# Expert token lists: loading and refilling of the per-slot index tiles moved from the scalar and sync queues to the gpsimd queue

A Trainium2 kernel in raw Bass, reviewed for correctness before it was run.

## The reference

~~~python
import math
import jax, jax.numpy as jnp
from jax import lax
import numpy as np
D_MODEL = 1024
BATCH = 1
SEQ = 1024
DEPTH = 1
EPS = 1e-6
MEM_LEN = 256
SSM_WIDTH = D_MODEL // 2
SSM_GROUP = 16
SSM_GROUPS = SSM_WIDTH // SSM_GROUP
SSM_STATE = 64
SGU_WIDTH = D_MODEL // 2
SGU_HEADS = 4
SGU_HEAD_DIM = SGU_WIDTH // SGU_HEADS
CHUNK = 128
XA_HEADS = 4
XA_HEAD_DIM = 128
XA_WIDTH = XA_HEADS * XA_HEAD_DIM
N_BRANCHES = 3
BRANCH_WIDTH = 512
IN_COLS = SSM_WIDTH + 2 * SGU_WIDTH + XA_WIDTH
N_GROUPS = 8
EXPERTS_PER_GROUP = 8
N_EXPERTS = N_GROUPS * EXPERTS_PER_GROUP
TOP_K = 2
D_FF_EXPERT = D_MODEL // 2
MOE_BLOCK = 128
kernel_name = "hybrid_s5_gmlp_memxattn_hmoe"
def rmsnorm(x, g):
    xf = x.astype(jnp.float32)
    y = xf * lax.rsqrt(jnp.mean(xf * xf, axis=-1, keepdims=True) + EPS)
    return (y * g.astype(jnp.float32)).astype(x.dtype)
def s5_ssm(u, lam_re, lam_im, log_dt, b_re, b_im, c_re, c_im, d_skip):
    f32 = jnp.float32
    bsz, s, _ = u.shape
    uf = u.astype(f32).reshape(bsz, s, SSM_GROUPS, SSM_GROUP)
    lam = lax.complex(lam_re.astype(f32), lam_im.astype(f32))
    dt = jnp.exp(log_dt.astype(f32))[:, None]
    lam_bar = jnp.exp(lam * dt)
    b = lax.complex(b_re.astype(f32), b_im.astype(f32))
    b_bar = ((lam_bar - 1.0) / lam)[..., None] * b
    bu = lax.complex(jnp.einsum('bsgh,gph->bsgp', uf, jnp.real(b_bar)),
                     jnp.einsum('bsgh,gph->bsgp', uf, jnp.imag(b_bar)))
    a = jnp.broadcast_to(lam_bar, bu.shape)
    def combine(left, right):
        a_l, x_l = left
        a_r, x_r = right
        return a_r * a_l, a_r * x_l + x_r
    _, states = lax.associative_scan(combine, (a, bu), axis=1)
    y = (jnp.einsum('bsgp,ghp->bsgh', jnp.real(states), c_re.astype(f32))
         - jnp.einsum('bsgp,ghp->bsgh', jnp.imag(states), c_im.astype(f32)))
    y = y + d_skip.astype(f32).reshape(SSM_GROUPS, SSM_GROUP) * uf
    return y.reshape(bsz, s, SSM_WIDTH).astype(u.dtype)
def spatial_gating(u, v, g_sgu, w_spatial, b_spatial):
    bsz, s, _ = v.shape
    v = rmsnorm(v, g_sgu)
    vc = v.reshape(bsz, s // CHUNK, CHUNK, SGU_HEADS, SGU_HEAD_DIM)
    mask = jnp.tril(jnp.ones((CHUNK, CHUNK), dtype=bool))
    w = jnp.where(mask, w_spatial, jnp.zeros_like(w_spatial))
    sv = jnp.einsum('hts,bcshd->bcthd', w, vc) + b_spatial.T[None, None, :, :, None]
    return u * sv.reshape(bsz, s, SGU_WIDTH)
def memory_cross_attention(q, mem_n, w_kv):
    bsz, s, _ = q.shape
    k, v = jnp.split(mem_n @ w_kv, 2, axis=-1)
    qh = q.reshape(bsz, s, XA_HEADS, XA_HEAD_DIM)
    kh = k.reshape(bsz, -1, XA_HEADS, XA_HEAD_DIM)
    vh = v.reshape(bsz, -1, XA_HEADS, XA_HEAD_DIM)
    scores = jnp.einsum('bshd,bmhd->bhsm', qh, kh).astype(jnp.float32) * (XA_HEAD_DIM ** -0.5)
    p = jax.nn.softmax(scores, axis=-1).astype(vh.dtype)
    o = jnp.einsum('bhsm,bmhd->bshd', p, vh)
    return o.reshape(bsz, s, XA_WIDTH)
def hybrid_mixer(h, mem, g_mix, g_mem, w_in, w_gate, b_gate, lam_re, lam_im, log_dt,
                 b_re, b_im, c_re, c_im, d_skip, w_glu, b_glu, g_sgu, w_spatial, b_spatial,
                 w_kv, w_branch, w_out):
    bsz, s, d = h.shape
    n = rmsnorm(h, g_mix)
    proj = n @ w_in
    x_ssm = proj[..., :SSM_WIDTH]
    uv = jax.nn.gelu(proj[..., SSM_WIDTH:SSM_WIDTH + 2 * SGU_WIDTH])
    q = proj[..., SSM_WIDTH + 2 * SGU_WIDTH:]
    y_s = jax.nn.gelu(s5_ssm(x_ssm, lam_re, lam_im, log_dt, b_re, b_im, c_re, c_im, d_skip))
    glu_a, glu_b = jnp.split(y_s @ w_glu + b_glu, 2, axis=-1)
    y_a = glu_a * jax.nn.sigmoid(glu_b)
    u, v = jnp.split(uv, 2, axis=-1)
    y_b = spatial_gating(u, v, g_sgu, w_spatial, b_spatial)
    y_c = memory_cross_attention(q, rmsnorm(mem, g_mem), w_kv)
    ys = jnp.stack([y_a, y_b, y_c], axis=2)
    br = jnp.einsum('bsic,icd->bsid', ys, w_branch)
    gates = jax.nn.sigmoid(n @ w_gate + b_gate).reshape(bsz, s, N_BRANCHES, d)
    merged = jnp.sum(gates * br, axis=2)
    return merged @ w_out
def hierarchical_moe(x, w_group, b_group, w_router, b_router, w1, w3, w2):
    bsz, s, d = x.shape
    t = bsz * s
    xf = x.reshape(t, d)
    group_logits = (xf @ w_group).astype(jnp.float32) + b_group.astype(jnp.float32)
    group_probs = jax.nn.softmax(group_logits, axis=-1)
    g_idx = jnp.argmax(group_logits, axis=-1)
    g_w = jnp.take_along_axis(group_probs, g_idx[:, None], axis=-1)[:, 0]
    all_logits = ((xf @ w_router).astype(jnp.float32) + b_router.astype(jnp.float32))
    all_logits = all_logits.reshape(t, N_GROUPS, EXPERTS_PER_GROUP)
    e_logits = jnp.take_along_axis(all_logits, g_idx[:, None, None], axis=1)[:, 0]
    top_vals, top_loc = lax.top_k(e_logits, TOP_K)
    e_w = jax.nn.softmax(top_vals, axis=-1)
    expert_ids = g_idx[:, None] * EXPERTS_PER_GROUP + top_loc
    weights = g_w[:, None] * e_w
    flat_e = expert_ids.reshape(-1)
    flat_tok = jnp.repeat(jnp.arange(t), TOP_K)
    flat_w = weights.reshape(-1)
    order = jnp.argsort(flat_e)
    sorted_e = flat_e[order]
    sorted_tok = flat_tok[order]
    sorted_w = flat_w[order]
    counts = jnp.bincount(flat_e, length=N_EXPERTS)
    padded = (counts + MOE_BLOCK - 1) // MOE_BLOCK * MOE_BLOCK
    start = jnp.cumsum(counts) - counts
    block_end = jnp.cumsum(padded)
    pstart = block_end - padded
    dest = pstart[sorted_e] + (jnp.arange(t * TOP_K) - start[sorted_e])
    n_blocks = -(-(t * TOP_K) // MOE_BLOCK) + N_EXPERTS
    buf = jnp.zeros((n_blocks * MOE_BLOCK, d), x.dtype).at[dest].set(xf[sorted_tok])
    block_expert = jnp.searchsorted(block_end, jnp.arange(n_blocks) * MOE_BLOCK, side='right')
    block_expert = jnp.minimum(block_expert, N_EXPERTS - 1)
    def expert_block(args):
        xb, e = args
        return (jax.nn.silu(xb @ w1[e]) * (xb @ w3[e])) @ w2[e]
    yb = lax.map(expert_block, (buf.reshape(n_blocks, MOE_BLOCK, d), block_expert))
    y_sorted = yb.reshape(-1, d)[dest] * sorted_w[:, None].astype(x.dtype)
    y = jnp.zeros((t, d), x.dtype).at[sorted_tok].add(y_sorted)
    return y.reshape(bsz, s, d)
def setup_inputs(seed: int = 0) -> dict:
    key = jax.random.key(seed)
    ks = iter(jax.random.split(key, 32))
    L = DEPTH
    f32 = jnp.float32
    def nrm(shape, scale):
        return jax.random.normal(next(ks), shape, f32) * scale
    def gain(shape):
        return 1.0 + nrm(shape, 0.01)
    x = nrm((BATCH, SEQ, D_MODEL), 1.0)
    mem = nrm((BATCH, MEM_LEN, D_MODEL), 1.0)
    g_mix = gain((L, D_MODEL))
    g_mem = gain((L, D_MODEL))
    w_in = nrm((L, D_MODEL, IN_COLS), D_MODEL ** -0.5)
    w_gate = nrm((L, D_MODEL, N_BRANCHES * D_MODEL), D_MODEL ** -0.5)
    b_gate = nrm((L, N_BRANCHES * D_MODEL), 0.01)
    lam_re = -0.5 + nrm((L, SSM_GROUPS, SSM_STATE), 0.01)
    lam_im = (jnp.pi * jnp.arange(SSM_STATE, dtype=f32))[None, None, :] + nrm((L, SSM_GROUPS, SSM_STATE), 0.01)
    log_dt = jax.random.uniform(next(ks), (L, SSM_GROUPS), f32, minval=math.log(1e-3), maxval=math.log(1e-1))
    b_re = nrm((L, SSM_GROUPS, SSM_STATE, SSM_GROUP), (2 * SSM_GROUP) ** -0.5)
    b_im = nrm((L, SSM_GROUPS, SSM_STATE, SSM_GROUP), (2 * SSM_GROUP) ** -0.5)
    c_re = nrm((L, SSM_GROUPS, SSM_GROUP, SSM_STATE), (2 * SSM_STATE) ** -0.5)
    c_im = nrm((L, SSM_GROUPS, SSM_GROUP, SSM_STATE), (2 * SSM_STATE) ** -0.5)
    d_skip = nrm((L, SSM_WIDTH), 1.0)
    w_glu = nrm((L, SSM_WIDTH, 2 * SSM_WIDTH), SSM_WIDTH ** -0.5)
    b_glu = nrm((L, 2 * SSM_WIDTH), 0.01)
    g_sgu = gain((L, SGU_WIDTH))
    w_spatial = nrm((L, SGU_HEADS, CHUNK, CHUNK), 0.5 * CHUNK ** -0.5)
    b_spatial = gain((L, SGU_HEADS, CHUNK))
    w_kv = nrm((L, D_MODEL, 2 * XA_WIDTH), D_MODEL ** -0.5)
    w_branch = nrm((L, N_BRANCHES, BRANCH_WIDTH, D_MODEL), BRANCH_WIDTH ** -0.5)
    w_out = nrm((L, D_MODEL, D_MODEL), D_MODEL ** -0.5)
    g_ffn = gain((L, D_MODEL))
    w_group = nrm((L, D_MODEL, N_GROUPS), D_MODEL ** -0.5)
    b_group = nrm((L, N_GROUPS), 0.01)
    w_router = nrm((L, D_MODEL, N_EXPERTS), D_MODEL ** -0.5)
    b_router = nrm((L, N_EXPERTS), 0.01)
    w1 = nrm((L, N_EXPERTS, D_MODEL, D_FF_EXPERT), D_MODEL ** -0.5)
    w3 = nrm((L, N_EXPERTS, D_MODEL, D_FF_EXPERT), D_MODEL ** -0.5)
    w2 = nrm((L, N_EXPERTS, D_FF_EXPERT, D_MODEL), D_FF_EXPERT ** -0.5)
    g_final = gain((D_MODEL,))
    return {"x": x, "mem": mem, "g_mix": g_mix, "g_mem": g_mem, "w_in": w_in,
            "w_gate": w_gate, "b_gate": b_gate, "lam_re": lam_re, "lam_im": lam_im,
            "log_dt": log_dt, "b_re": b_re, "b_im": b_im, "c_re": c_re, "c_im": c_im,
            "d_skip": d_skip, "w_glu": w_glu, "b_glu": b_glu, "g_sgu": g_sgu,
            "w_spatial": w_spatial, "b_spatial": b_spatial, "w_kv": w_kv,
            "w_branch": w_branch, "w_out": w_out, "g_ffn": g_ffn, "w_group": w_group,
            "b_group": b_group, "w_router": w_router, "b_router": b_router,
            "w1": w1, "w3": w3, "w2": w2, "g_final": g_final}
def reference(x, mem, g_mix, g_mem, w_in, w_gate, b_gate, lam_re, lam_im, log_dt, b_re, b_im,
              c_re, c_im, d_skip, w_glu, b_glu, g_sgu, w_spatial, b_spatial, w_kv, w_branch,
              w_out, g_ffn, w_group, b_group, w_router, b_router, w1, w3, w2, g_final):
    h = x
    for l in range(DEPTH):
        h = h + hybrid_mixer(h, mem, g_mix[l], g_mem[l], w_in[l], w_gate[l], b_gate[l],
                             lam_re[l], lam_im[l], log_dt[l], b_re[l], b_im[l], c_re[l],
                             c_im[l], d_skip[l], w_glu[l], b_glu[l], g_sgu[l], w_spatial[l],
                             b_spatial[l], w_kv[l], w_branch[l], w_out[l])
        h = h + hierarchical_moe(rmsnorm(h, g_ffn[l]), w_group[l], b_group[l], w_router[l],
                                 b_router[l], w1[l], w3[l], w2[l])
    return rmsnorm(h, g_final)
_drawn_inputs = setup_inputs
def setup_inputs(seed=0):
    import zlib
    import numpy as np
    out = dict(_drawn_inputs(seed))
    spreads = {}
    factors = {'g_mix': 7.347,
     'g_mem': 8.0,
     'b_gate': 8.0,
     'lam_re': 64.0,
     'lam_im': 15.854,
     'log_dt': 26.055,
     'b_re': 30.8,
     'b_im': 15.333,
     'c_re': 20.574,
     'c_im': 24.789,
     'b_glu': 21.645,
     'g_sgu': 8.0,
     'b_spatial': 7.808,
     'g_ffn': 5.304,
     'b_group': 4.051,
     'b_router': 21.876,
     'g_final': 33.547}
    for name, (base, spread) in spreads.items():
        noise = np.random.default_rng([zlib.crc32(name.encode()), seed]).standard_normal(out[name].shape)
        drawn = base * np.exp(spread * noise) if base else spread * noise
        out[name] = __import__('jax').numpy.asarray(drawn.astype(out[name].dtype))
    for name, factor in factors.items():
        out[name] = (out[name] * factor).astype(out[name].dtype)
    return out
~~~

## The kernel before

This version passed the check below.

Parts that the change does not touch are left out, as marked.

~~~python
from contextlib import ExitStack
import math
import concourse.bass as bass
from concourse import mybir
F32 = mybir.dt.float32
I32 = mybir.dt.int32
U32 = mybir.dt.uint32
ALU = mybir.AluOpType
ACT = mybir.ActivationFunctionType
AX = mybir.AxisListType
P = 128
D = 1024
KD = D // P
T = 1024
NT = T // P
HALF = 512
MEM = 256
NM = MEM // P
W = 512
KW = W // P
HEADS = 4
G = 32
GH = 16
NP_ = 64
PAIRS = G // 2
STEP = 8
CH = T // STEP
QUADS = 4
QP = PAIRS // QUADS
NG, PER = 8, 8
E = NG * PER
FF = 512
CAP = 32
QUARTERS = P // CAP
SLOTS = 4
TURNS = E // SLOTS
COLS = T // CAP
OUTS = 4
UNITS = E + 2 * T // CAP
SLOT_UNITS = TURNS + 2 * T // CAP
FIRST = 1000
LIGHT = 8
SPREAD_OVER = E - SLOTS - LIGHT
SPREAD = 47
ROUTES = E + NG
SETS = 3 * KD // 2
PRODUCTS = 7
BLENDS = 4 * (SETS - KD // 2)
EPS = 1e-6
N_SSM, N_BIAS = 12, 6
UP_INC = 16 * 2
ANG, SIN, COS = 14, 30, 32
ROUND = 1.5 * 2 ** 23
TURN_MID = 0.0019350051879882812
TURN_LOW = 2 * math.pi - 6.28125 - TURN_MID
QK_SCALE = 128 ** -0.5
# ... lines 57 to 74 left out
def program(nc, x, mem, g_mix, g_mem, w_in, w_gate, b_gate, lam_re, lam_im, log_dt, b_re, b_im,
# ... lines 76 to 78 left out
    with ctx:
        def sb(name, shape, dt=F32):
            return ctx.enter_context(nc.sbuf_tensor(name, shape, dt))
        def sem(name):
            return ctx.enter_context(nc.semaphore(name))
        act_bank = [ctx.enter_context(nc.psum_tensor(f"act_bank{i}", [P, 512], F32)) for i in range(4)]
        dve_bank = [ctx.enter_context(nc.psum_tensor(f"dve_bank{i}", [P, 512], F32)) for i in range(4)]
# ... lines 86 to 115 left out
        choice_w = sb("choice_w", [P, 2, NT])
        spans = sb("spans", [1, 5, E], I32)
        by_expert = sb("by_expert", [E, 12])
        tokens = sb("tokens", [CAP, SLOTS, COLS], I32)
        gather_idx = sb("gather_idx", [CAP, 1], I32)
        nT = norm_store[:, :].rearrange("p (k t) -> p k t", k=KD)
# ... lines 122 to 124 left out
        XC = mid_store[:, 0:4096].rearrange("c (g n) -> c g n", g=G)
# ... lines 126 to 128 left out
        YC = unit[5][:, :].rearrange("c (s z q g h) -> c z q s g h", s=STEP, z=2, q=QUADS, g=QP)
        YC_phase = unit[5][:, :].rearrange("c (s w) -> c s w", s=STEP)
        XC_skip = mid_store[:, 0:4096].rearrange("c (z q g s h) -> c z q g s h", z=2, q=QUADS, g=QP, s=STEP)
        CO = [unit[n][:, 0:PAIRS * 9 * GH].rearrange("p (j t h) -> p j t h", j=PAIRS, t=9) for n in (4, 9)]
# ... lines 133 to 148 left out
        KT = unit[10][0:GH, :].rearrange("h (g t) -> h g t", g=G)
        prep_tmp = unit[10][:, :]
        UT = [unit[10][:, 1024 * s:1024 * (s + 1)].rearrange("p (g c) -> p g c", g=2 * QP) for s in range(2)]
# ... lines 152 to 217 left out
        FQ, DQ = FF // QUARTERS, D // QUARTERS
# ... lines 219 to 233 left out
        xf_dram = nc.dram_tensor("xf_rows", [T, D], F32, kind="Internal").ap()
        h_dram = nc.dram_tensor("h_rows", [T, D], F32, kind="Internal").ap()
        table_dram = nc.dram_tensor("expert_token_table", [E * T, 1], I32, kind="Internal").ap()
        table_of = table_dram.rearrange("(e p n) a -> e p (n a)", e=E, p=CAP)
        y_dram = nc.dram_tensor("unit_results", [UNITS * CAP, D], F32, kind="Internal").ap()
        act_filled, act_drained = sem("act_filled"), sem("act_drained")
# ... lines 240 to 268 left out
        merged, xf_made, xf_stored = sem("merged"), sem("xf_made"), [sem(f"xf_stored{s}") for s in range(2)]
        table_cleared, routed, table_filled = sem("table_cleared"), sem("routed"), sem("table_filled")
        table_blank, tile_routed, rows_picked, weighted = (
            sem("table_blank"), sem("tile_routed"), sem("rows_picked"), sem("weighted"))
        tokens_loaded = [sem(f"tokens_loaded{s}") for s in range(SLOTS)]
        units_known, order_known = sem("units_known"), sem("order_known")
        group_max, group_sum, hot_made = sem("group_max"), sem("group_sum"), sem("hot_made")
        tokens_cleared = sem("tokens_cleared")
        up_loaded = [sem(f"up_loaded{s}") for s in range(SLOTS)]
        down_loaded = [sem(f"down_loaded{s}") for s in range(SLOTS)]
        per_slot = {n: [sem(f"{n}{s}") for s in range(SLOTS)] for n in
                    ("hid_ready", "hidT_ready", "y_ready", "y_drained", "y_stored")}
        gu_made, silu_made = sem("gu_made"), sem("silu_made")
# ... lines 282 to 328 left out
        def rank_job(i):
            return job(dve_jobs, "out", 4 * i + 7 if i < NT - 2 else 4 * NT - 2 + (i - NT + 2))
        last_of = range(E - SLOTS, E)
        def in_sequence(c, shift):
            return nc.s_assert_within(c + shift, 0, UNITS - 1, skip_runtime_bounds_check_because=(
                "the units of all experts are at most UNITS"))
        def each_unit(eng, body, enter=None):
            with eng.Fori(0, TURNS) as t:
                for s in range(SLOTS):
                    at = bass.ds(t * SLOTS + s, 1)
                    first = eng.value_load(spans[0:1, 0, at], min_val=0, max_val=SLOT_UNITS)
                    end = eng.value_load(spans[0:1, 1, at], min_val=0, max_val=SLOT_UNITS)
                    shift = eng.value_load(spans[0:1, 2, at], min_val=0, max_val=2 * UNITS)
                    own = enter(s, t, first) if enter else first
                    with eng.Fori(first, end) as c:
                        body(c, s, in_sequence(c, shift), t, own)
        block = ctx.enter_context(nc.Block())
        @block.sync
        def _(sp):
# ... lines 348 to 402 left out
            def gate_weights(n):
                at = (n % 3) * D + 2 * P * (n // 3)
                sp.dma_start(w_gate_s[n % 2], w_gate[0][:, at:at + 2 * P].rearrange("(k p) c -> p k c", p=P)
                             ).then_inc(gate_loaded[n % 2], 16)
            def branch_weights(n):
                at = 2 * P * (n // 3)
                sp.dma_start(w_br_s[n % 2], w_branch[0][n % 3][:, at:at + 2 * P].rearrange("(k p) c -> p k c", p=P)
                             ).then_inc(branch_loaded[n % 2], 16)
            sp.wait_ge(act_filled, jobs_end(act_jobs, "k"))
# ... lines 412 to 427 left out
            def expert_up(w_up, s, halves=(0, 1)):
                for z in halves:
                    sp.dma_start(w13[s][:, z].rearrange("p k n -> p (k n)"),
                                 w_up[z].rearrange("e (p k) n -> p (e k n)", p=P)).then_inc(up_loaded[s], 16)
            def expert_down(w_down, s):
                sp.dma_start(w2s[s].rearrange("p k n -> p (k n)"), w_down.rearrange("e (p k) n -> p (e k n)", p=P)
                             ).then_inc(down_loaded[s], 16)
            def expert(at):
                return (w1[0][at], w3[0][at]), w2[0][at]
            sp.wait_ge(merged, BLENDS)
            for i in range(2):
                sp.dma_start(rows_in[i][:, :], x_tiles[i]).then_inc(x_loaded[i], 16)
            sp.wait_ge(product_made, PRODUCTS * SETS)
            sp.wait_ge(dve_filled, jobs_end(dve_jobs, "branches"))
            sp.dma_start(w_route[:, :, 0:NG], w_group[0].rearrange("(p k) n -> p k n", p=P)
                         ).then_inc(w_loaded["route"], 16)
            sp.dma_start(w_route[:, :, NG:], w_router[0].rearrange("(p k) n -> p k n", p=P)
                         ).then_inc(w_loaded["route"], 16)
            for e in range(2):
                up, down = expert(bass.ds(e, 1))
                expert_up(up, e)
                expert_down(down, e)
                for i in range(2 + 2 * e, 4 + 2 * e):
                    sp.wait_ge(h_stored[i % 2], 16 * (i // 2))
                    sp.wait_ge(xf_made, i - 1)
                    sp.dma_start(rows_in[i % 2][:, :], x_tiles[i]).then_inc(x_loaded[i % 2], 16)
            for i in range(6, NT):
                sp.wait_ge(h_stored[i % 2], 16 * (i // 2))
                sp.wait_ge(xf_made, i - 1)
                sp.dma_start(rows_in[i % 2][:, :], x_tiles[i]).then_inc(x_loaded[i % 2], 16)
            sp.wait_ge(dve_filled, out_job(NT - 1) + 2)
            up, down = expert(bass.ds(2, 1))
            expert_up(up, 2)
            expert_down(down, 2)
            up, down = expert(bass.ds(3, 1))
            expert_up(up, 3, halves=(0,))
            for s in range(2):
                sp.wait_ge(h_stored[s], 16 * (NT // 2))
                sp.wait_ge(xf_stored[s], 16 * (NT // 2))
            sp.wait_ge(act_filled, jobs_end(act_jobs, "xfT"))
            expert_down(down, 3)
            sp.wait_ge(rows_picked, 1)
            expert_up(up, 3, halves=(1,))
            def refill(e, s):
                first = sp.value_load(spans[0:1, 0, bass.ds(e, 1)], min_val=0, max_val=SLOT_UNITS)
                chosen_expert = sp.value_load(spans[0:1, 4, bass.ds(e, 1)], min_val=0, max_val=E - 1)
                up, down = expert(bass.ds(chosen_expert, 1))
                sp.wait_ge(per_slot["hid_ready"][s], first)
                sp.dma_start(tokens[:, s], table_of[bass.ds(chosen_expert, 1)].rearrange("e p n -> (e p) n")
                             ).then_inc(tokens_loaded[s], 16)
                expert_up(up, s)
                sp.wait_ge(per_slot["y_ready"][s], first)
                expert_down(down, s)
            with sp.Fori(1, TURNS) as t:
                for s in range(SLOTS):
                    refill(t * SLOTS + s, s)
            last = sp.value_load(spans[0:1, 1, E - SLOTS:E - SLOTS + 1], min_val=0, max_val=SLOT_UNITS)
            sp.wait_ge(per_slot["hid_ready"][0], last)
            for i in range(NT):
                sp.dma_start(h_late[:, i], h_dram[i * P:(i + 1) * P]).then_inc(row_loaded[i], 16)
            sp.wait_ge(per_slot["y_ready"][0], last)
            sp.dma_start(final_gain, bc(g_final, 0, P)).then_inc(gain_loaded["final"], 16)
            for i in range(NT):
                b = i % OUTS
                sp.wait_ge(out_made[i % 2], i // 2 + 1)
                sp.dma_start(out[0].rearrange("(i p) d -> i p d", p=P)[i], mix_out[b]).then_inc(out_stored[b], 16)
            for b in range(OUTS):
                sp.wait_ge(out_stored[b], 16 * NT // OUTS)
        @block.gpsimd
        def _(pool):
            step = Steps(pool, pool_step)
            step(nc.gpsimd.memset(ident[:, :], 0.0))
            nc.gpsimd.affine_select(out=ident[:, :], in_=ident[:, :], compare_op=ALU.not_equal, fill=1.0, base=0,
                                    pattern=[[-1, P]], channel_multiplier=1).then_inc(consts_made, 1)
            nc.gpsimd.memset(consts[:, 0:1], EPS).then_inc(consts_made, 1)
            nc.gpsimd.memset(consts[:, 1:2], math.pi / 2).then_inc(consts_made, 1)
            nc.gpsimd.memset(unit[6][:, :], 0.0).then_inc(toep_cleared, 1)
            nc.gpsimd.iota(token_id[:, :], [[P, NT]], base=0, channel_multiplier=1).then_inc(masks_made, 1)
            blank = now.bitcast(I32)
            nc.gpsimd.memset(no_token[:, :], T).then_inc(masks_made, 1)
            nc.gpsimd.memset(blank, T).then_inc(table_blank, 1)
            pool.wait_ge(table_blank, 1)
            pool.dma_start(table_dram.rearrange("(p n) a -> p (n a)", p=P), blank).then_inc(table_cleared, 16)
            def complex_mul(o, x, y, tmp):
                for dst, a, b, op in ((tmp[0], x[0], y[0], ALU.mult), (tmp[1], x[1], y[1], ALU.mult),
                                      (tmp[2], x[0], y[1], ALU.mult), (tmp[3], x[1], y[0], ALU.mult),
                                      (o[0], tmp[0], tmp[1], ALU.subtract), (o[1], tmp[2], tmp[3], ALU.add)):
                    step(nc.gpsimd.tensor_tensor(dst, a, b, op))
            for s in range(2):
                pool.wait_ge(row_normed[s], NT // 2)
            pool.wait_ge(phase_seeded, 2)
            pool.wait_ge(toep_cleared, 1)
            for z in range(2):
                rows = (E + z * (UNITS - E) // 2) * CAP
                for n in range(2):
                    a = rows + n * 4 * P
                    pool.dma_start(y_dram[a:a + 4 * P].rearrange("(p b) d -> p (b d)", p=P), unit[6][:, :]
                                   ).then_inc(results_cleared, 16)
# ... lines 526 to 569 left out
                step(nc.gpsimd.tensor_tensor(s1, a21, a22, ALU.add))
                step(nc.gpsimd.tensor_tensor(s2, s1, a11, ALU.subtract))
                step(nc.gpsimd.tensor_tensor(a21, a11, a21, ALU.subtract))
                nc.gpsimd.tensor_tensor(s4, a12, s2, ALU.subtract).then_inc(weights_summed, 1)
            for n in range(2):
                sum_weights(n)
            pool.wait_ge(act_filled, score_job(NT - 1) + 2)
            for k in range(KW):
                step(nc.gpsimd.tensor_tensor(T1[k], nB[0][1][:, k], nB[0][0][:, k], ALU.subtract))
            pool.sem_inc(terms_made, 1)
            for k in range(KW):
                step(nc.gpsimd.tensor_tensor(T2[k], nB[1][1][:, k], T1[k], ALU.subtract))
            pool.sem_inc(terms_made, 1)
            pool.wait_ge(act_filled, u_job(NT - 1) + 1)
            for k in range(KW):
                step(nc.gpsimd.tensor_tensor(T3[k], nB[1][1][:, k], T3[k], ALU.subtract))
            pool.sem_inc(terms_made, 1)
            pool.wait_ge(dve_filled, attend_job(NT - 1, 2) + 1)
            for k in range(KW):
                if k == 2:
                    pool.wait_ge(branch_b, NT)
                step(nc.gpsimd.tensor_tensor(T4[k], nB[1][0][:, k], T2[k], ALU.subtract))
            pool.sem_inc(terms_made, 1)
            for n in range(2, SETS):
                sum_weights(n)
            pool.wait_ge(product_made, PRODUCTS * (SETS - 1) + 3)
            pool.dma_start(gain_a[:, :], bc(g_ffn[0], 0, P)).then_inc(gain_loaded["ffn"], 16)
            pool.wait_ge(product_made, PRODUCTS * SETS)
            pool.wait_ge(dve_filled, jobs_end(dve_jobs, "branches"))
            step(nc.gpsimd.memset(ones, 1.0))
            nc.gpsimd.affine_select(out=lower, in_=ones, compare_op=ALU.is_gt, fill=0.0, base=0,
                                    pattern=[[1, P]], channel_multiplier=-1).then_inc(masks_made, 1)
            nc.gpsimd.iota(rev, [[-1, E]], base=FIRST, channel_multiplier=0,
                           allow_small_or_imprecise_dtypes=True).then_inc(masks_made, 1)
            nc.gpsimd.iota(id_col, [[0, 1]], base=0, channel_multiplier=1,
                           allow_small_or_imprecise_dtypes=True).then_inc(masks_made, 1)
            nc.gpsimd.memset(xg, 0.0).then_inc(tokens_cleared, 1)
            pool.wait_ge(table_cleared, 16)
            pool.wait_ge(masks_made, 2)
            pool.wait_ge(tokens_cleared, 1)
            pool.indirect_dma_start(xg, None, x[0], bass.IndirectOffsetOnAxis(ap=no_token[:, 0:1], axis=0),
                                    bounds_check=T - 1, oob_is_err=False).then_inc(tok_gathered, 16)
            for i in range(NT):
                pool.wait_ge(tile_routed, i + 1)
                for c in range(2):
                    pool.indirect_dma_start(
                        table_dram, bass.IndirectOffsetOnAxis(ap=table_row[:, c, i:i + 1], axis=0),
                        token_id[:, i:i + 1], None).then_inc(table_filled, 16)
            pool.wait_ge(routed, 1)
            def gather(idx, u):
                pool.wait_ge(tok_gathered, u * 16 + 16)
                pool.nop(nofuse=True)
                nc.gpsimd.tensor_copy(gather_idx[:, :], idx).then_inc(idx_copied, 1)
                pool.wait_ge(idx_copied, u + 1)
                pool.wait_ge(tok_turned, u + 1)
                pool.nop(nofuse=True)
                pool.indirect_dma_start(xg, None, xf_dram,
                                        bass.IndirectOffsetOnAxis(ap=gather_idx[:, 0:1], axis=0),
                                        bounds_check=T - 1, oob_is_err=False).then_inc(tok_gathered, 16)
            def unit_work(c, s, u, t, first):
                column = nc.s_assert_within(c - first, 0, COLS - 1, skip_runtime_bounds_check_because=(
                    "an expert has at most T tokens"))
                gather(tokens[:, s, bass.ds(column, 1)], u)
            def expert_tokens(s, t, first):
                pool.wait_ge(tokens_loaded[s], (t + 1) * 16)
                pool.nop(nofuse=True)
                return first
            each_unit(pool, unit_work, expert_tokens)
            units = (pool.value_load(spans[0:1, 1, E - 1:E], min_val=0, max_val=SLOT_UNITS)
                     + pool.value_load(spans[0:1, 2, E - 1:E], min_val=0, max_val=UNITS))
            gather(no_token[:, :], units)
            last = [pool.value_load(spans[0:1, 1, e:e + 1], min_val=0, max_val=SLOT_UNITS) for e in last_of]
            for s in range(SLOTS):
                pool.wait_ge(per_slot["y_stored"][s], last[s] * (16 * QUARTERS) + 16 * QUARTERS)
            pool.nop(nofuse=True)
            for i in range(NT):
                for c in range(2):
                    pool.indirect_dma_start(y_pick[i][c], None, y_dram,
                                            bass.IndirectOffsetOnAxis(ap=y_row[:, c, i:i + 1], axis=0)
                                            ).then_inc(picked[i], 16)
        @block.tensor
        def _(pe):
            def act_bank_for(n):
                if n >= 4:
                    pe.wait_ge(act_drained, n - 3)
                return act_bank[n % 4]
            def dve_bank_for(n):
                if n >= 4:
                    pe.wait_ge(dve_drained, n - 3)
                return dve_bank[n % 4]
            def accumulate(out_, pairs, first=True):
                for n, (stationary, moving) in enumerate(pairs):
                    ins = nc.tensor.matmul(out_, stationary, moving, start=first and n == 0,
                                           stop=n == len(pairs) - 1)
                return ins
            def turn(bank, blocks, rows=P):
                for n, block_ in enumerate(blocks):
                    ins = nc.tensor.transpose(bank[:, n * rows:(n + 1) * rows], block_, ident[0:rows, 0:rows])
                return ins
            pe.wait_ge(consts_made, 3)
            def x_turn(a, b):
                for i in range(a, b):
                    pe.wait_ge(row_normed[i % 2], i // 2 + 1)
                    bank = act_bank_for(x_job(i))
                    turn(bank, [x_rows[i][:, k * P:(k + 1) * P] for k in range(4)]).then_inc(act_filled, 1)
                    bank = dve_bank_for(job(dve_jobs, "x", i))
                    turn(bank, [x_rows[i][:, k * P:(k + 1) * P] for k in range(4, 8)]).then_inc(dve_filled, 1)
            def v_tiles(a, b):
                for i in range(a, b):
                    pe.wait_ge(act_drained, x_job(i) + 1)
                    pe.wait_ge(dve_drained, job(dve_jobs, "x", i) + 1)
                    bank = act_bank_for(v_job(i))
                    ins = accumulate(bank[:, :], [(nT[:, k, i * P:(i + 1) * P], w_v[:, k]) for k in range(KD)])
                    ins.then_inc(act_filled, 1)
            def ssm_proj(a, b):
                for s in range(a, b):
# ... lines 686 to 705 left out
            for q in range(QUADS):
                for g2 in range(2):
                    bank = dve_bank_for(job(dve_jobs, "kernel", 2 * q + g2))
                    lanes = slice(64 * g2, 64 * g2 + 64)
                    for j in range(QP):
                        for r in range(2):
# ... lines 712 to 734 left out
            def chunk_out(q):
# ... lines 736 to 742 left out
                for g2 in range(2):
                    lanes = slice(64 * g2, 64 * g2 + 64)
                    for j in range(QP):
                        for r in range(2):
# ... lines 747 to 863 left out
            sum_a, sum_e, sum_b = act_bank[0], act_bank[1], act_bank[2]
            def product(bank, stationary, moving, first):
                for k in range(KW):
                    ins = nc.tensor.matmul(bank[:, :], stationary[k], moving[k], start=first and k == 0,
                                           stop=k == KW - 1, skip_group_check=True)
                ins.then_inc(product_made, 1)
# ... lines 870 to 969 left out
            def turn_tokens(u):
                pe.wait_ge(tok_gathered, (u + 2) * 16)
                pe.nop(nofuse=True)
                turn(dve_bank[0], [xg[:, k * P:(k + 1) * P] for k in range(KD)], CAP).then_inc(tok_turned, 1)
            def work(c, s, u, t, first):
                pe.wait_ge(xT_ready, u + 1)
                pe.wait_ge(up_loaded[s], (t + 1) * UP_INC)
# ... lines 977 to 991 left out
            turn_tokens(0)
            each_unit(pe, work)
            pe.sem_inc(gu_made, 1)
            pe.wait_ge(diag_made, 1)
            for i in range(0, NT, 2):
                pe.wait_ge(row_loaded[i], 32)
                pe.wait_ge(picked[i], 32)
                for z in range(2):
                    cols = slice(z * HALF, (z + 1) * HALF)
                    accumulate(sum_bank[i // 2][z], [(choice_diag[:, i // 2, c], y_pick[i][c][:, cols]) for c in range(2)]
                               + [(ident[:, :], h_late[:, i, cols])]).then_inc(half_summed, 1)
        @block.scalar
        def _(act):
# ... lines 1005 to 1024 left out
            def squares(q):
                for i in range(4 * q, 4 * q + 4):
                    act.wait_ge(row_loaded[i], 16)
                    step(nc.scalar.activation(square_x[i % 2], x_rows[i], ACT.Square, scale=D ** -0.5,
                                              accum_out=meansq[:, i:i + 1]))
                at = slice(4 * q, 4 * q + 4)
                nc.scalar.activation(root[:, at], meansq[:, at], ACT.Sqrt, bias=consts[:, 0:1]).then_inc(x_root, 1)
            def x_turned(a, b):
                for i in range(a, b):
# ... lines 1034 to 1123 left out
            drain("vm1", 0, vm[:, 1])
            for i in range(NT):
                if i + 1 < NT:
                    exponents(i + 1)
                z, m = i // KW, i % KW
                drain_job(u_job(i), uT[:, m, z * HALF:(z + 1) * HALF], ACT.Gelu_apprx_tanh)
            for n in range(SETS):
                def blended(c):
                    return job(dve_jobs, "branches", 4 * (n - 1) + c) + 1
                def open_gate(c, src, m):
                    at = 2 * (n // 3) + m
                    nc.scalar.activation(gates[c], src, ACT.Sigmoid, bias=gate_bias[:, n % 3, at:at + 1]
                                         ).then_inc(gate_open, 1)
                act.wait_ge(product_made, PRODUCTS * n + 1)
                if n:
                    act.wait_ge(dve_drained, blended(0))
                nc.scalar.activation(gates[0], act_bank[0][:, :], ACT.Copy).then_inc(base_kept, 1)
                act.wait_ge(product_made, PRODUCTS * n + 2)
                nc.scalar.activation(gates[3], act_bank[1][:, :], ACT.Copy).then_inc(base_kept, 1)
                act.wait_ge(product_made, PRODUCTS * n + 3)
                if n:
                    act.wait_ge(dve_drained, blended(3))
                nc.scalar.activation(gates[1], act_bank[0][:, :], ACT.Copy).then_inc(base_kept, 1)
                act.wait_ge(gate_summed, 3 * n + 1)
                open_gate(0, gates[0], 0)
                act.wait_ge(gate_summed, 3 * n + 2)
                open_gate(3, gates[3], 1)
                act.wait_ge(product_made, PRODUCTS * n + 6)
                open_gate(2, act_bank[0][:, :], 1)
                act.wait_ge(gate_summed, 3 * n + 3)
                open_gate(1, gates[1], 0)
            act.wait_ge(merged, BLENDS)
            for i in range(NT):
                s = i % 2
                act.wait_ge(dve_drained, out_job(i) + 2)
                if i >= 2:
                    act.wait_ge(xf_stored[s], 16 * (i // 2))
                    act.wait_ge(act_filled, job(act_jobs, "xfT", 2 * i - 2))
                act.dma_start(h_dram[i * P:(i + 1) * P], rows_in[s][:, :]).then_inc(h_stored[s], 16)
                mean_root(rows_in[s][:, :], rows_norm[s][:, :], s)
                act.wait_ge(xf_made, i + 1)
                act.dma_start(xf_dram[i * P:(i + 1) * P], rows_norm[s][:, :]).then_inc(xf_stored[s], 16)
                for n in range(2):
                    if i >= 2:
                        act.wait_ge(dve_filled, logits_job(i - 2) + 1)
                    drain("xfT", 2 * i + n, xfT[s][:, 4 * n:4 * n + 4], shape=("p (k t) -> p k t", dict(k=4)))
            act.wait_ge(group_max, 1)
            nc.scalar.activation(exp_out, exp_in, ACT.Exp).then_inc(group_sum, 1)
            act.wait_ge(table_filled, 16 * 2 * NT)
            for s in range(SLOTS):
                act.dma_start(tokens[:, s], table_of[s]).then_inc(tokens_loaded[s], 16)
            act.wait_ge(routed, 1)
            act.wait_ge(weighted, 1)
            step(nc.scalar.activation(table_mark[:, 0:1], consts[:, 0:1], ACT.Silu))
            for s in range(SLOTS):
                act.sem_inc(per_slot["y_drained"][s], 1)
                act.sem_inc(per_slot["y_stored"][s], 16 * QUARTERS)
            def gate(units):
                act.wait_ge(gu_made, units)
                nc.scalar.activation(silu_g, act_bank[0][:, 0:FQ], ACT.Silu).then_inc(silu_made, 1)
            def unit_work(c, s, u, t, row_shift):
                gate(u + 2)
                act.wait_ge(per_slot["y_ready"][s], c + 1)
                act.wait_ge(per_slot["y_stored"][s], c * (16 * QUARTERS) + 16 * QUARTERS)
                nc.scalar.activation(y_rows[s], y_bank[s][:, 0:DQ], ACT.Copy).then_inc(per_slot["y_drained"][s], 1)
                act.wait_ge(per_slot["y_drained"][s], c + 2)
                row = in_sequence(c, row_shift - UNITS)
                for z in range(QUARTERS):
                    act.dma_start(y_dram[bass.ds(row * CAP, CAP), z * DQ:(z + 1) * DQ],
                                  y_rows[s][z * CAP:(z + 1) * CAP]).then_inc(per_slot["y_stored"][s], 16)
            def result_rows(s, t, first):
                return act.value_load(spans[0:1, 3, bass.ds(t * SLOTS + s, 1)], min_val=0, max_val=2 * UNITS)
            gate(1)
            each_unit(act, unit_work, result_rows)
            for i in range(0, NT, 2):
                for z in range(2):
                    act.wait_ge(half_summed, i + z + 1)
                    step(nc.scalar.activation(square_out[:, z * HALF:(z + 1) * HALF], sum_bank[i // 2][z], ACT.Square,
                                              scale=D ** -0.5, accum_out=meansq[:, i:i + 1] if z else half_square))
                step(nc.scalar.activation(meansq[:, i:i + 1], meansq[:, i:i + 1], ACT.Identity, bias=half_square))
                act.wait_ge(odd_summed, i // 2 + 1)
                step(nc.scalar.activation(square_out, h_late[:, i + 1], ACT.Square, scale=D ** -0.5,
                                          accum_out=meansq[:, i + 1:i + 2]))
                nc.scalar.activation(root[:, i:i + 2], meansq[:, i:i + 2], ACT.Sqrt, bias=consts[:, 0:1]
                                     ).then_inc(out_root, 1)
        @block.vector
        def _(dve):
            v = nc.vector
            step = Steps(dve, dve_step)
            def inverse_root(a, b):
                at = slice(a, b)
                step(v.tensor_scalar(var[:, at], meansq[:, at], EPS, None, ALU.add))
                step(v.reciprocal(rstd[:, at], root[:, at]))
                step(v.tensor_tensor(var[:, at], var[:, at], rstd[:, at], ALU.mult))
                step(v.tensor_tensor(var[:, at], var[:, at], rstd[:, at], ALU.mult))
                step(v.tensor_scalar(var[:, at], var[:, at], -0.5, 1.5, ALU.mult, ALU.add))
                step(v.tensor_tensor(rstd[:, at], rstd[:, at], var[:, at], ALU.mult))
            def norm(dst, src, s, gain):
                return v.scalar_tensor_tensor(out=dst, in0=src, scalar=rstd[:, s:s + 1], in1=gain,
# ... lines 1223 to 1384 left out
            def make_state(q):
                ph = [phase[r][:, q * QP:(q + 1) * QP] for r in range(2)]
                cut = slice(0, CH - 1)
                z = [rot_tmp[1][:, :, cut], rot_tmp[3][:, :, cut]]
                w_ = [rot_tmp[0][:, :, cut], rot_tmp[2][:, :, cut]]
# ... lines 1390 to 1516 left out
            def residual(i):
                s = i % 2
                dve.wait_ge(x_loaded[s], 16 * (2 + i // 2))
                for z in range(2):
                    n = out_job(i) + z
                    dve.wait_ge(dve_filled, n + 1)
                    cols = slice(z * HALF, (z + 1) * HALF)
                    v.tensor_tensor(rows_in[s][:, cols], dve_bank[n % 4][:, :], rows_in[s][:, cols], ALU.add
                                    ).then_inc(dve_drained, 1)
# ... lines 1526 to 1562 left out
            dve.wait_ge(masks_made, 5)
            ts(base_col, id_col, float(SLOTS), ALU.min)
            ts(open_col, id_col, float(SLOTS - 1), ALU.subtract, 0.0, ALU.max)
            ts(open_col, open_col, 1.0, ALU.min)
            ts(rev_col, id_col, -1.0, ALU.mult, float(FIRST), ALU.add)
# ... lines 1568 to 1602 left out
            mac(key_row, n_units[0:E, :], float(E), rev[0:E, :])
            v.memset(key_row[:, 0:SLOTS], 1e9).then_inc(units_known, 1)
            dve.wait_ge(units_known, 1)
            ts(lighter, key_row, key_col, ALU.is_lt)
# ... lines 1607 to 1622 left out
            step(v.tensor_copy(n_at, moved[:, 0]))
            for s in range(SLOTS):
                step(v.tensor_tensor_scan(end_at[:, s:E:SLOTS], ones[0:1, 0:TURNS], n_at[:, s:E:SLOTS], 0.0,
                                          ALU.mult, ALU.add))
            tt(first_at, end_at, n_at, ALU.subtract)
            step(v.tensor_tensor_scan(shift_at, ones[0:1, 0:E], n_at, 0.0, ALU.mult, ALU.add))
            tt(shift_at, shift_at, end_at, ALU.subtract)
            tt(row_at0, moved[:, 1], first_at, ALU.subtract)
            ts(row_at0, row_at0, float(UNITS), ALU.add)
            v.tensor_copy(spans[0:1, 4], moved[:, 2]).then_inc(dve_drained, 1)
            dve.wait_ge(dve_drained, n + 1)
            v.tensor_copy(spans[0:1, 0:4], in_order[:, 1:5]).then_inc(routed, 1)
            dve.wait_ge(routed, 1)
            step(v.tensor_tensor_scan(all_ends, ones[:, 0:E], n_units, 0.0, ALU.mult, ALU.add))
# ... lines 1637 to 1648 left out
            def take_tokens(u):
                dve.wait_ge(tok_turned, u + 2)
                v.tensor_copy(xT, dve_bank[0][:, 0:KD * CAP].rearrange("p (k t) -> p k t", k=KD)
                              ).then_inc(xT_ready, 1)
            def unit_work(c, s, u, t, first):
                dve.wait_ge(silu_made, u + 1)
                v.tensor_tensor(hid, silu_g, act_bank[0][:, FQ:2 * FQ], ALU.mult).then_inc(per_slot["hid_ready"][s], 1)
# ... lines 1656 to 1658 left out
            take_tokens(0)
            each_unit(dve, unit_work)
            for n in range(NT // 2):
                for c in range(2):
                    ts(choice_diag[:, n, c], ident[:, :], choice_w[:, c, 2 * n:2 * n + 1], ALU.mult)
            v.tensor_copy(route_mark[:, :], choice_diag[:, NT // 2 - 1, 1, 0:1]).then_inc(diag_made, 1)
            def finish(i):
# ... lines 1666 to 1670 left out
                for z in range(2):
                    cols = slice(z * HALF, (z + 1) * HALF)
                    ins = norm(mix_out[i % OUTS][:, cols], sum_bank[i // 2][z], i, final_gain[:, cols])
                ins.then_inc(out_made[0], 1)
# ... lines 1675 to 1685 left out
_INS = ["x", "mem", "g_mix", "g_mem", "w_in", "w_gate", "b_gate", "lam_re", "lam_im", "log_dt", "b_re", "b_im",
        "c_re", "c_im", "d_skip", "w_glu", "b_glu", "g_sgu", "w_spatial", "b_spatial", "w_kv", "w_branch",
        "w_out", "g_ffn", "w_group", "b_group", "w_router", "b_router", "w1", "w3", "w2", "g_final"]
def kernel(**inputs):
    import numpy as np
    import concourse.bacc as bacc
    from concourse.bass_utils import run_bass_kernel_spmd as run
    nc = bacc.Bacc("TRN2", target_bir_lowering=False, num_devices=1)
    arrays, args = {}, []
    for name in _INS:
        a = np.ascontiguousarray(inputs[name])
        arrays[f"in_{name}"] = a
        args.append(nc.dram_tensor(f"in_{name}", a.shape, mybir.dt.from_np(a.dtype), kind="ExternalInput").ap())
    args.append(nc.dram_tensor("out_0", (1, T, D), F32, kind="ExternalOutput").ap())
# ... lines 1700 to 1702 left out
~~~

## The change

The MoE phase keeps, for each of four weight slots, a small tile with the token ids of the expert now in that slot. The change lets the gpsimd engine, the only reader of these tiles, load them itself: the first four once its own scatters into the table have landed, and each later one as soon as it has issued the last gather of the slot's previous expert. The sync queue is left with weights only, and the scalar engine no longer waits for the table before the expert phase. The last turn is peeled off the loop so that no list is fetched past the last expert.

~~~diff
--- before.py
+++ after.py
@@ -472,10 +472,8 @@
                 first = sp.value_load(spans[0:1, 0, bass.ds(e, 1)], min_val=0, max_val=SLOT_UNITS)
                 chosen_expert = sp.value_load(spans[0:1, 4, bass.ds(e, 1)], min_val=0, max_val=E - 1)
                 up, down = expert(bass.ds(chosen_expert, 1))
                 sp.wait_ge(per_slot["hid_ready"][s], first)
-                sp.dma_start(tokens[:, s], table_of[bass.ds(chosen_expert, 1)].rearrange("e p n -> (e p) n")
-                             ).then_inc(tokens_loaded[s], 16)
                 expert_up(up, s)
                 sp.wait_ge(per_slot["y_ready"][s], first)
                 expert_down(down, s)
             with sp.Fori(1, TURNS) as t:
@@ -614,8 +612,11 @@
                 for c in range(2):
                     pool.indirect_dma_start(
                         table_dram, bass.IndirectOffsetOnAxis(ap=table_row[:, c, i:i + 1], axis=0),
                         token_id[:, i:i + 1], None).then_inc(table_filled, 16)
+            pool.wait_ge(table_filled, 16 * 2 * NT)
+            for s in range(SLOTS):
+                pool.dma_start(tokens[:, s], table_of[s]).then_inc(tokens_loaded[s], 16)
             pool.wait_ge(routed, 1)
             def gather(idx, u):
                 pool.wait_ge(tok_gathered, u * 16 + 16)
                 pool.nop(nofuse=True)
@@ -629,13 +630,24 @@
             def unit_work(c, s, u, t, first):
                 column = nc.s_assert_within(c - first, 0, COLS - 1, skip_runtime_bounds_check_because=(
                     "an expert has at most T tokens"))
                 gather(tokens[:, s, bass.ds(column, 1)], u)
-            def expert_tokens(s, t, first):
+            def expert_units(s, t, at):
+                first = pool.value_load(spans[0:1, 0, at], min_val=0, max_val=SLOT_UNITS)
+                end = pool.value_load(spans[0:1, 1, at], min_val=0, max_val=SLOT_UNITS)
+                shift = pool.value_load(spans[0:1, 2, at], min_val=0, max_val=2 * UNITS)
                 pool.wait_ge(tokens_loaded[s], (t + 1) * 16)
                 pool.nop(nofuse=True)
-                return first
-            each_unit(pool, unit_work, expert_tokens)
+                with pool.Fori(first, end) as c:
+                    unit_work(c, s, in_sequence(c, shift), t, first)
+            with pool.Fori(0, TURNS - 1) as t:
+                for s in range(SLOTS):
+                    expert_units(s, t, bass.ds(t * SLOTS + s, 1))
+                    next_expert = pool.value_load(spans[0:1, 4, bass.ds((t + 1) * SLOTS + s, 1)], min_val=0, max_val=E - 1)
+                    pool.dma_start(tokens[:, s], table_of[bass.ds(next_expert, 1)].rearrange("e p n -> (e p) n")
+                                   ).then_inc(tokens_loaded[s], 16)
+            for s in range(SLOTS):
+                expert_units(s, TURNS - 1, slice(E - SLOTS + s, E - SLOTS + s + 1))
             units = (pool.value_load(spans[0:1, 1, E - 1:E], min_val=0, max_val=SLOT_UNITS)
                      + pool.value_load(spans[0:1, 2, E - 1:E], min_val=0, max_val=UNITS))
             gather(no_token[:, :], units)
             last = [pool.value_load(spans[0:1, 1, e:e + 1], min_val=0, max_val=SLOT_UNITS) for e in last_of]
@@ -1168,11 +1180,8 @@
                         act.wait_ge(dve_filled, logits_job(i - 2) + 1)
                     drain("xfT", 2 * i + n, xfT[s][:, 4 * n:4 * n + 4], shape=("p (k t) -> p k t", dict(k=4)))
             act.wait_ge(group_max, 1)
             nc.scalar.activation(exp_out, exp_in, ACT.Exp).then_inc(group_sum, 1)
-            act.wait_ge(table_filled, 16 * 2 * NT)
-            for s in range(SLOTS):
-                act.dma_start(tokens[:, s], table_of[s]).then_inc(tokens_loaded[s], 16)
             act.wait_ge(routed, 1)
             act.wait_ge(weighted, 1)
             step(nc.scalar.activation(table_mark[:, 0:1], consts[:, 0:1], ACT.Silu))
             for s in range(SLOTS):
~~~

## The check

The check is the build for the chip, then a run in the instruction-level simulator with its race detector on. The run must end, and the outputs must be finite and agree with the reference within bounds. The ways it can end:

A. it passes
B. a data race: two accesses to the same memory (SBUF, PSUM or DRAM) that nothing orders, a PSUM bank conflict among them
C. a semaphore race: a wait that different increments can meet, or an increment or clear that is not ordered with a wait and can change what the wait sees
D. deadlock or hang: instructions wait on each other for ever, whether the build finds the cycle, the simulator stops, or the run times out
E. NaN or inf turns up in an output or on the way
F. wrong values: finite, but they differ from the reference by more than the check allows
G. a read of memory that was never written or still holds another tile's data, or an access out of bounds
H. the build refuses the kernel: no space, an operand or instruction that the hardware rules do not allow, or a check of the builder such as low-precision accumulation
I. the chip stops the program with an error

## The review, before the run

**tokens[:, s], write after read.** The reader is `nc.gpsimd.tensor_copy(gather_idx[:, :], idx).then_inc(idx_copied, 1)`. Pool itself runs `pool.wait_ge(idx_copied, u + 1)` before it issues the gather. By the time it issues the refill, the slot's last copy has therefore completed. Each expert's load was still awaited through `tokens_loaded[s]`. Safe.

**tokens_loaded[s] counts.** There is one initial load plus 15 in `pool.Fori(0, TURNS - 1)`, which makes 16 × 16 = 256. The waits are (t+1)·16 for t = 0..14, then 256 in the peeled turn. Only one load per slot is in flight, since the wait precedes the next issue. Safe.

**Indices.** The next list is `(t + 1) * SLOTS + s`, at most 15·4+3 = 63, so row 4 of `spans` stays in bounds. It is the same row that the old `refill` used. The peeled slices cover 60..63. The `[32, 32]` shapes on both sides are unchanged.

**table_dram.** Eight tiles with two scatters each give 16·16 = 256, which equals `16 * 2 * NT`. The initial loads follow that wait on Pool, and every later load is behind it in program order.

**spans.** Pool reads it only after `pool.wait_ge(routed, 1)`. Row 4 is ordered before `routed` through `dve_drained`.

**SP and ACT remainder.** `sp.wait_ge(per_slot["hid_ready"][s], first)` now guards `expert_up` directly. The ACT credits on `y_drained` and `y_stored` come earlier but remain initial credits. Pool no longer waits for SP refills, but `tok_turned` still throttles it. No cycle appears.

**Build.** A Pool DMA with a register-held DRAM offset is new in the code shown, as is one more register in the loop. Both look ordinary.

**xf_dram, least trusted.** Every call of `gather` reads `xf_dram`. ACT writes it with `act.dma_start(xf_dram[...], rows_norm[s][:, :]).then_inc(xf_stored[s], 16)`, four stores per parity, so completion means `xf_stored[s] >= 64`.

- ACT's own waits reach `16 * (i // 2)`, which is 48 at i = 6 and i = 7. By these waits ACT therefore never sees tiles 6 and 7 land.
- The only visible wait for 64 is on SP, before `expert_down(down, 3)`. That leads to weight loads for slot 3 and not to Pool's first gathers.
- Pool's remaining waits before its first gather are `tile_routed`, `table_filled`, `routed`, `tokens_loaded`, `tok_gathered`, `idx_copied` and `tok_turned`. The routing path from tile 7 starts from `xf_made` and the `xfT` transposes, which need `rows_norm` and not the completed store.

Before the change, `tokens_loaded` came from ACT DMAs issued behind the `xf_dram` stores on the same queue. If the race detector treats one queue as in order, the first list's completion covered the stores of tiles 6 and 7. That is the one visible path from these stores to the gather.

The Trainium skill's DMA page says that same-queue DMAs do not in fact complete in order, so the old path was weak on the chip. It can still be what satisfied the simulator. The lists now travel on the Pool queue, whose only predecessors are Pool's own DMAs, so that path is gone. The first gathers would then read rows of `xf_dram` with no order against the last two stores.

What could save it is a wait on `xf_stored` in the omitted vector or tensor lines, for example ahead of `routed` or ahead of the first `tok_turned` credit, which is also not shown. No memory reuse seen here calls for one. The natural place would be Pool, and Pool's code from the scatters to the gathers is fully visible without it.

**Numerics.** The arithmetic is unchanged. If the stores land in time, the values are the same.

Chances: A 0.41, B 0.46, C 0.03, D 0.03, E 0.01, F 0.01, G 0.01, H 0.04, I 0.00.

Forecast: B

## The result

The version failed with a data race.

~~~text
RaceCondition: Single-core race (core 0)
READ(xf_rows) without proper synchronization with prior op WRITE(xf_rows) that updates xf_stored0 to 64, but this READ only waited on xf_stored0 >= 48. Both are SDMA packets (numbered per (queue, engine) ring, over the whole run, in the order their producers registered them): prior is packets on HWDGE queue of Activation (qActDynamicHW) engines 0,1,2,3,4,5,6,7,8,9,10,11,12,13,14,15 (#14 on engine 0); current is packet #30 on SWDGE queue 0 (qPoolDynamic) engine 11: different DMA queues, and nothing but a waited semaphore orders packets across queues. Remedy: wait the earlier DMA's semaphore bef [cut]
Prior Instruction I-5112 : ACT DMACopy wait:S[xf_made]>=7 out=[dt.float32@xf_rows_set+786432:[[1024, 128], [1, 1024]]] in=[dt.float32@rows_store_set+2048:[[4096, 128], [1, 1024]]] queue=qActDynamicHW mode=Copy oob_is_err=True cce_op=AluOpType.bypass single_packet=False ant_dge_precooked=True  update:S[xf_stored0]+=16
Current Instruction I-946 :  PL DMACopy out=[dt.float32@gain_b_set:[[1024, 32], [1, 1024]]] in=[dt.float32@xf_rows_set:[[1024, 1024], [1, 1024]], dt.int32@gather_idx_set:[[1, 32], [1, 1]], R[Pool_val_1023_944]] queue=qPoolDynamic mode=Copy oob_is_err=False cce_op=AluOpType.bypass single_packet=False ant_dge_precooked=False  update:S[tok_gathered]+=16
  F
~~~

## The repair

A later version passed the same check. Against the failing version:

~~~diff
--- before.py
+++ after.py
@@ -610,18 +610,20 @@
             for i in range(NT):
                 pool.wait_ge(tile_routed, i + 1)
                 for c in range(2):
                     pool.indirect_dma_start(
                         table_dram, bass.IndirectOffsetOnAxis(ap=table_row[:, c, i:i + 1], axis=0),
                         token_id[:, i:i + 1], None).then_inc(table_filled, 16)
             pool.wait_ge(table_filled, 16 * 2 * NT)
             for s in range(SLOTS):
                 pool.dma_start(tokens[:, s], table_of[s]).then_inc(tokens_loaded[s], 16)
+            for s in range(2):
+                pool.wait_ge(xf_stored[s], 16 * (NT // 2))
             pool.wait_ge(routed, 1)
             def gather(idx, u):
                 pool.wait_ge(tok_gathered, u * 16 + 16)
                 pool.nop(nofuse=True)
                 nc.gpsimd.tensor_copy(gather_idx[:, :], idx).then_inc(idx_copied, 1)
                 pool.wait_ge(idx_copied, u + 1)
                 pool.wait_ge(tok_turned, u + 1)
                 pool.nop(nofuse=True)
                 pool.indirect_dma_start(xg, None, xf_dram,
~~~

## Why

**The fault.** The expert gathers on the gpsimd queue read `xf_dram`. The scalar queue writes it with `act.dma_start(xf_dram[i * P:(i + 1) * P], rows_norm[s][:, :]).then_inc(xf_stored[s], 16)`. After the change, nothing before the first gather waits for the last of those stores to complete.

**The arithmetic.** Each parity receives four stores, so `xf_stored[s]` ends at 64. The scalar engine waits `16 * (i // 2)` for the buffer it is about to reuse, which is 48 at i = 6 and at i = 7.

The tool's prior write starts at element 786432, which is row 768 and so tile 6. It waited for `S[xf_made]>=7`, which is `i + 1` for i = 6, and it raises `xf_stored0` to 64. The current read is a Pool DMACopy from `xf_rows` indexed by `gather_idx`, which is the gather.

The scalar engine issues the tile 6 store before that tile's `xfT` drains. Routing therefore carries the issue of the store, and the earlier wait for 48, onward to Pool. It does not carry the store's completion. That fits "this READ only waited on xf_stored0 >= 48". Part of the routing path is left out above, so this link is an inference.

**Why the version before passed.** The first lists were loaded by `act.dma_start(tokens[:, s], table_of[s])`, on the same scalar queue as the stores and after them. Pool waited on `tokens_loaded[s]`, so it inherited the order of that queue. Later lists came from the sync queue, after its own wait for `16 * (NT // 2)` = 64 on both parities. Moving both loads to Pool removed both paths.

The sync queue still waits for 64, but what follows that wait is the remaining weight loads of slot 3 and the sync queue's later loads. In the first turn the gathers of slot 0 come before slot 3's work and do not depend on those loads. The message gives the rule: "different DMA queues, and nothing but a waited semaphore orders packets across queues".

**The repair.** It adds two lines on Pool: `for s in range(2):` and `pool.wait_ge(xf_stored[s], 16 * (NT // 2))`. They wait for 64 on each parity, the full count of all eight stores. Every gather from `xf_dram` follows in Pool's program order. The earlier gather through `no_token` reads `x[0]` and is not concerned.

This cures the fault: the reader now waits on the writer's own completion semaphore. The repair changes nothing else, and the moved loads, the refill index and the peeled last turn stay as they were. The version with the repair passed.

**Not settled.** The tool names only the store of tile 6. The store of tile 7 is unordered by the same count on `xf_stored[1]`, but no report of it is shown. The message does not say which gather, in which trip, was caught. That the old order came from the scalar queue fits the tool's wording, but no run isolates it.

## On a chip

The order is missing on a chip too: the Trainium skill's DMA page names the full count of a completion semaphore as the ordering a kernel author has, and no wait here supplies it for these stores, so a gather could fetch old contents for tokens 768 to 1023. In the code the stores are issued before the long routing chain that the gathers wait for, so on timing harm is unlikely but not excluded. No run on a chip is shown.

## The review in hindsight

The review was right, at 0.46 for B against 0.41 for passing. The deciding step was to leave the buffer that had moved and ask what else its semaphore had carried: "Before the change, `tokens_loaded` came from ACT DMAs issued behind the `xf_dram` stores on the same queue." It also listed Pool's remaining waits and set the needed 64 against the 48 that the scalar engine reaches. The tool printed the same two numbers.

One remark goes too far: "same-queue DMAs do not in fact complete in order, so the old path was weak on the chip". The DMA page does say that completion is not first-in, first-out per issuing engine. Its example, though, is a later DMA on one engine following an earlier one on 16.

Here the stores have 128 rows and the list loads an outer dimension of 32, so by the page's rule both should use 16 engines. The page also says that each engine's semaphore increment lands only after that engine's earlier writes. Read that way, the full count of `tokens_loaded` did cover the stores. The old order was accidental, but not shown to be unsound.

## What to carry to other kernels

When a DMA moves to another queue, list everything that its completion semaphore ordered, not only the bytes it carries. An earlier DMA on the old queue may have been covered by it, and that cover does not follow to the new queue.

For each reader of a DRAM buffer, find a wait for the writer's full count, or for that of a later DMA on the same queue that covers it, that is itself ordered before that reader; the sync queue's wait for 64 was not. A wait written for reuse of a staging buffer can stop one store short, as 48 against 64 did here.
